# A change to a kernel

A Trainium2 kernel in Tile. Each change is traced through the code before it is run; then its result is given, and at the end why.

## The inputs

From the reference program:

~~~python
D_MODEL = 1024
BATCH = 1
SEQ = 2048
DEPTH = 2
MEM_LEN = 256
MIX_W = D_MODEL
GROUP_W = MIX_W // 4
N_FOX_HEADS = 4
N_SB_HEADS = 4
N_MLA_HEADS = 4
N_MEM_HEADS = 4
HEAD_DIM = GROUP_W // 4
MLA_Q_RANK = 256
MLA_KV_RANK = 128
MLA_NOPE = HEAD_DIM
MLA_ROPE = 32
MLA_V = GROUP_W // N_MLA_HEADS
ROPE_THETA = 10000.0
BLOCK_Q = 128
LN_EPS = 1e-5
RMS_EPS = 1e-6
FOX_FORGET_BIAS_INIT = 3.0
DEEPNORM_ALPHA = (2 * DEPTH) ** 0.25
DEEPNORM_BETA = (8 * DEPTH) ** -0.25
SPLIT_SIZES = (GROUP_W, GROUP_W, GROUP_W, N_FOX_HEADS,
               GROUP_W, GROUP_W, GROUP_W,
               MLA_Q_RANK, MLA_KV_RANK, MLA_ROPE,
               GROUP_W,
               MIX_W)
IN_COLS = sum(SPLIT_SIZES)
kernel_name = 'hybrid_fox_stickbreak_mla_memory_deepnorm'
_drawn_inputs = setup_inputs
def setup_inputs(seed: int = 0) -> dict:
    key = jax.random.key(seed)
    ks = jax.random.split(key, 18)
    f32 = jnp.float32
    nrm = lambda k, shape: jax.random.normal(k, shape, f32)
    return {
        'x': nrm(ks[0], (BATCH, SEQ, D_MODEL)),
        'mem': nrm(ks[1], (BATCH, MEM_LEN, D_MODEL)),
        'ln_in_g': 1.0 + 0.02 * nrm(ks[2], (D_MODEL,)),
        'ln_in_b': 0.02 * nrm(ks[3], (D_MODEL,)),
        'mem_ln_g': 1.0 + 0.02 * nrm(ks[4], (D_MODEL,)),
        'mem_ln_b': 0.02 * nrm(ks[5], (D_MODEL,)),
        'w_in': nrm(ks[6], (DEPTH, D_MODEL, IN_COLS)) * D_MODEL ** -0.5,
        'b_forget': FOX_FORGET_BIAS_INIT + 0.1 * nrm(ks[7], (DEPTH, N_FOX_HEADS)),
        'mla_q_norm_g': 1.0 + 0.02 * nrm(ks[8], (DEPTH, MLA_Q_RANK)),
        'w_mla_q_up': nrm(ks[9], (DEPTH, MLA_Q_RANK, N_MLA_HEADS * (MLA_NOPE + MLA_ROPE))) * MLA_Q_RANK ** -0.5,
        'mla_kv_norm_g': 1.0 + 0.02 * nrm(ks[10], (DEPTH, MLA_KV_RANK)),
        'w_mla_kv_up': nrm(ks[11], (DEPTH, MLA_KV_RANK, N_MLA_HEADS * (MLA_NOPE + MLA_V))) * MLA_KV_RANK ** -0.5,
        'w_mem_kv': nrm(ks[12], (DEPTH, D_MODEL, 2 * GROUP_W)) * D_MODEL ** -0.5,
        'w_out': nrm(ks[13], (DEPTH, MIX_W, D_MODEL)) * (MIX_W ** -0.5 * DEEPNORM_BETA),
        'ln_g': 1.0 + 0.02 * nrm(ks[14], (DEPTH, D_MODEL)),
        'ln_b': 0.02 * nrm(ks[15], (DEPTH, D_MODEL)),
    }
def setup_inputs(seed=0):
    import zlib
    import numpy as np
    out = dict(_drawn_inputs(seed))
    spreads = {}
    factors = {'mem': 3.798,
     'ln_in_g': 2.77,
     'ln_in_b': 2.906,
     'mem_ln_g': 8.0,
     'mem_ln_b': 8.0,
     'b_forget': 64.0,
     'mla_q_norm_g': 8.0,
     'w_mla_q_up': 3.846,
     'mla_kv_norm_g': 8.0,
     'w_mla_kv_up': 3.198,
     'w_mem_kv': 3.494}
    for name, (base, spread) in spreads.items():
        noise = np.random.default_rng([zlib.crc32(name.encode()), seed]).standard_normal(out[name].shape)
        drawn = base * np.exp(spread * noise) if base else spread * noise
        out[name] = __import__('jax').numpy.asarray(drawn.astype(out[name].dtype))
    for name, factor in factors.items():
        out[name] = (out[name] * factor).astype(out[name].dtype)
    return out
~~~

## The kernel

This version passes the check below. Parts that the changes do not touch are left out, as marked.

~~~python
import math
from contextlib import ExitStack
import concourse.bass as bass
import concourse.tile as tile
from concourse import mybir
from concourse.masks import make_identity
from concourse._compat import with_exitstack
F16 = mybir.dt.float16
BF16 = mybir.dt.bfloat16
F32 = mybir.dt.float32
I32 = mybir.dt.int32
AF = mybir.ActivationFunctionType
ALU = mybir.AluOpType
AX = mybir.AxisListType
D = 1024
S = 2048
DEPTH = 2
MEM = 256
P = 128
KC = D // P
NT = S // P
NCH = S // 512
LN_EPS = 1e-5
RMS_EPS = 1e-6
ALPHA = (2 * DEPTH) ** 0.25
HEAD_SCALE = 0.125
MLA_SCALE = 96.0 ** -0.5
EXPM = 0x7F800000
NEG = -1.0e38
C_Q = {"fox": 0, "sb": 772, "mem": 1956}
C_K = {"fox": 256, "sb": 1028}
C_V = {"fox": 512, "sb": 1284}
C_F, C_CQ, C_KR, C_G = 768, 1540, 1924, 2212
E20 = 2.0 ** -20
LEAST = 2.0 ** -103
NSC = 240
TOP = 2.0 ** 15
LN_TOP = 15.0 * math.log(2.0)
MEM_AT = 1
SCORE_AHEAD = {"fox": 60}
PLAN = [['lat'], ['fox0'], ['fox1'], ['mla0'], ['mla1'], ['mem0', 'sb0'], ['mem1', 'sb1']]
TURNS = {'mem': [1, 1, 1, 0, 0, 1, 0, 0]}
KCOF = {"fox": 0, "sb": 2, "mla": 4, "mem": 6}
@with_exitstack
def hybrid_kernel(ctx: ExitStack, tc: tile.TileContext, x, mem, ln_in_g, ln_in_b, mem_ln_g, mem_ln_b,
                  w_in, b_forget, mla_q_norm_g, w_mla_q_up, mla_kv_norm_g, w_mla_kv_up, w_mem_kv,
                  w_out, ln_g, ln_b, cos_t, sin_t, cs_d, out):
    nc = tc.nc
    x = x[0]
    mem = mem[0]
    out = out[0]
    def pool(name, bufs, space=None):
        if space is None:
            return ctx.enter_context(tc.tile_pool(name=name, bufs=bufs))
        return ctx.enter_context(tc.tile_pool(name=name, bufs=bufs, space=space))
    cp = pool("cp", 1)
    hp = pool("hp", NCH)
    kp = pool("kp", 5)
    vp = pool("vp", 5)
    qp = pool("qp", 2)
    stp = pool("stp", 2)
    rawp = pool("rawp", 5)
    wp = pool("wp", 6)
    ptp = pool("ptp", 2)
    sbp = pool("sbp", 8)
    phl = pool("phl", 3)
    gp = pool("gp", 3)
    op = pool("op", 1)
    smp = pool("smp", 12)
    sm2 = pool("sm2", 2)
    scp = pool("scp", 1)
    ps_s = pool("ps_s", 4, bass.MemoryType.PSUM)
    ps_o = pool("ps_o", 2, bass.MemoryType.PSUM)
    ps_p = pool("ps_p", 2, bass.MemoryType.PSUM)
    dr = pool("dr", 1, bass.MemoryType.DRAM)
    V, A, G, T = nc.vector, nc.scalar, nc.gpsimd, nc.tensor
    dma = nc.sync.dma_start
    dmaT = nc.sync.dma_start_transpose
    uid = [0]
    def nm(s):
        uid[0] += 1
        return f"{s}_{uid[0]}"
    id_bf = cp.tile([P, P], BF16, name="id_bf")
    make_identity(nc, id_bf)
    ones_bf = cp.tile([8, P], BF16, name="ones_bf")
    G.memset(ones_bf, 1.0)
    id_f = cp.tile([P, P], F32, name="id_f")
    make_identity(nc, id_f)
    masks = {}
    for kind, base in (("c", 0), ("s", -1)):
        m = cp.tile([P, P], BF16, name="mask_" + kind)
# ... lines 92 to 94 left out
    sc_all = scp.tile([P, NSC], F32, name="sc_all")
    sc_at = [0]
    def sc_tile(n=1):
        sc_at[0] += n
        assert sc_at[0] <= NSC
        return sc_all[:, sc_at[0] - n:sc_at[0]]
    def pow2(bound, n=1):
        s, u = sc_tile(n), sc_tile(n)
        V.tensor_scalar(s.bitcast(I32), bound.bitcast(I32), EXPM, EXPM, op0=ALU.bitwise_and, op1=ALU.bitwise_xor)
        V.tensor_scalar(u.bitcast(I32), bound.bitcast(I32), EXPM, None, op0=ALU.bitwise_and)
        V.tensor_scalar(u, u, 0.5, None, op0=ALU.mult)
        return s, u
    def to_bound(m):
        V.tensor_scalar(m, m, 2.0 ** -13, LEAST, op0=ALU.mult, op1=ALU.max)
    def absmax(dst, src):
        V.tensor_reduce(dst, src, axis=AX.X, op=ALU.max, apply_absolute_value=True)
    def allmax(m, n):
        e = smp.tile([P, 8], F32, name=nm("am"), tag="am", bufs=4)
        V.tensor_scalar(e[:, :n].bitcast(I32), m[:, :n].bitcast(I32), EXPM, None, op0=ALU.bitwise_and)
        ps = ps_p.tile([P, 512], F32, name=nm("pm"), tag="p")
        T.matmul(ps[0:n, 0:P], e.bitcast(BF16)[:, 1:2 * n:2], id_bf, start=True, stop=True)
        t = smp.tile([8, 2], F32, name=nm("at"), tag="at", bufs=4)
        V.tensor_reduce(t[0:n, 0:1], ps[0:n, 0:P], axis=AX.X, op=ALU.max)
        d = smp.tile([8, 8], BF16, name=nm("ad"), tag="ad", bufs=4)
        V.tensor_scalar(d[0:n, 0:n], id_bf[0:n, 0:n], t[0:n, 0:1], None, op0=ALU.mult)
        T.matmul(ps[:, P:P + n], ones_bf[0:n, :], d[0:n, 0:n], start=True, stop=True)
        return ps[:, P:P + n]
    def split(hi, lo, src, s, eng=0):
        A.activation(hi, src, AF.Copy, scale=s)
        V.scalar_tensor_tensor(lo, src, s, hi, op0=ALU.mult, op1=ALU.subtract)
    def raw_tile():
        return rawp.tile([P, 512], F32, name=nm("raw"), tag="raw")
    def wprep(groups, extra=None):
        m = smp.tile([P, 8], F32, name=nm("wm"), tag="wm", bufs=4)
        t = smp.tile([P, 2], F32, name=nm("wt"), tag="wt", bufs=4)
        raws, at = [], 0
        for g, (srcs, _) in enumerate(groups):
            own = []
            for j, src in enumerate(srcs):
                for a in range(2):
                    r = raw_tile()
                    dma(r.rearrange("p (k n) -> p k n", n=P), src[a * 512:(a + 1) * 512].rearrange("(k p) n -> p k n", p=P))
                    absmax(m[:, at:at + 1], r)
                    at += 1
                    own.append(r)
            n = 2 * len(srcs)
            V.tensor_reduce(t[:, g:g + 1], m[:, at - n:at], axis=AX.X, op=ALU.max)
            raws.append(own)
        n = len(groups)
        if extra:
            extra(t[:, n:n + 1])
            n += 1
        to_bound(t[:, :n])
        ss, us = pow2(allmax(t, n), n)
        out = []
        for g, (srcs, dst) in enumerate(groups):
            res, s = [], ss[:, g:g + 1]
            for j in range(len(srcs)):
                if dst is None:
                    w = wp.tile([P, 2, KC, P], F16, name=nm("w"), tag="w")
                    res.append(w)
                for a in range(2):
                    rv = raws[g][2 * j + a].rearrange("p (k n) -> p k n", n=P)
                    if dst is None:
                        split(w[:, 0, a * 4:a * 4 + 4], w[:, 1, a * 4:a * 4 + 4], rv, s)
                    else:
                        his, los = dst(j, 0, a), dst(j, 1, a)
                        c = 4 // len(his)
                        for i in range(len(his)):
                            split(his[i], los[i], rv[:, i * c:(i + 1) * c], s)
            out.append((res, s, us[:, g:g + 1]))
        if extra:
            out.append((ss[:, n - 1:n], us[:, n - 1:n]))
        return out
    def bound_gb(g, b, f):
        m = smp.tile([P, 8], F32, name=nm("gb"), tag="gb", bufs=4)
        absmax(m[:, 0:1], g)
        if b is None:
            V.tensor_scalar(m[:, 2:3], m[:, 0:1], f * 2.0 ** -13, LEAST, op0=ALU.mult, op1=ALU.max)
        else:
            absmax(m[:, 1:2], b)
            V.tensor_scalar(m[:, 2:3], m[:, 0:1], m[:, 1:2], f, op0=ALU.add, op1=ALU.mult)
            to_bound(m[:, 2:3])
        return pow2(m[:, 2:3])
    def rsqrt(v, n, pool=False):
        y = smp.tile([P, 8], F32, name=nm("ry"), tag="ry", bufs=4)[:, :n]
        t = smp.tile([P, 8], F32, name=nm("rt"), tag="rt", bufs=4)[:, :n]
        A.activation(y, v, AF.Sqrt)
        V.reciprocal(y, y)
        if pool:
            G.tensor_tensor(t, y, v, op=ALU.mult)
            G.tensor_tensor(t, t, y, op=ALU.mult)
            G.tensor_scalar(t, t, -0.5, 1.5, op0=ALU.mult, op1=ALU.add)
            G.tensor_tensor(v, t, y, op=ALU.mult)
            return
        V.tensor_tensor(t, y, v, op=ALU.mult)
        V.scalar_tensor_tensor(t, t, -0.5, y, op0=ALU.mult, op1=ALU.mult)
        V.scalar_tensor_tensor(v, t, 1.5, y, op0=ALU.add, op1=ALU.mult)
    def granule(name, shape=(P, 1024), dt=F32):
        return sbp.tile(list(shape), dt, name=nm(name), tag="sb")
    def load_gb(g, b, scaled=True):
        t = [granule("gb"), granule("gb")]
        for a, row in zip(t, (g, b)):
            dma(a, row.partition_broadcast(P))
        if not scaled:
            return t, None, None
        s, u = bound_gb(t[0], t[1], 32.0)
        for a in t:
            V.tensor_scalar(a, a, s, None, op0=ALU.mult)
        return t, s, u
    def layer_norm(xs, gb, spread=(), pool=False):
        n = len(xs)
        mv = smp.tile([P, 2, 4], F32, name=nm("mv"), tag="mv", bufs=4)
        for t, xt in enumerate(xs):
            st = sm2.tile([P, 2, 6], F32, name=nm("bst"), tag="bst")
            xv = xt.rearrange("p (a f) -> p a f", a=2)
            for a in range(2):
                V.bn_stats(st[:, a], xv[:, a])
            V.bn_aggr(mv[:, :, t], st)
        V.tensor_scalar(mv[:, 1, :n], mv[:, 1, :n], LN_EPS, None, op0=ALU.add)
        rsqrt(mv[:, 1, :n], n, pool)
        for t, xt in enumerate(xs):
            V.scalar_tensor_tensor(xt, xt, mv[:, 0, t:t + 1], gb[0], op0=ALU.subtract, op1=ALU.mult)
            if t in spread:
                A.activation(xt, xt, AF.Copy, scale=mv[:, 1, t:t + 1])
                G.tensor_tensor(xt, xt, gb[1], op=ALU.add)
            else:
                V.scalar_tensor_tensor(xt, xt, mv[:, 1, t:t + 1], gb[1], op0=ALU.mult, op1=ALU.add)
    def to_T(xt, dst, pool_lo):
        hi, lo, both = hl_tile(D)
        A.copy(hi, xt)
        (G if pool_lo else V).tensor_tensor(lo, xt, hi, op=ALU.subtract)
        dmaT(dst, both)
    def mm3(ps, lw, rw, first=True, last=True):
        n = len(lw)
        for k in range(n):
            (lh, ll), (rh, rl) = lw[k], rw[k]
            T.matmul(ps, lh, rh, start=(first and k == 0), stop=False)
            T.matmul(ps, lh, rl, start=False, stop=False)
            T.matmul(ps, ll, rh, start=False, stop=(last and k == n - 1))
    def stack(ps, s, dst, n=512):
        for h in range(2):
            src = ps[h * 64:(h + 1) * 64, :n]
            sh = s if isinstance(s, float) else s[h * 64:(h + 1) * 64]
            A.activation(dst[0:64, h, :n], src, AF.Copy, scale=sh)
            V.scalar_tensor_tensor(dst[64:128, h, :n], src, sh, dst[0:64, h, :n], op0=ALU.mult, op1=ALU.subtract)
    def q_stack(ps, s, dst):
        stack(ps, s, dst[:, :, 0])
        dma(dst[0:64, :, 1], dst[64:128, :, 0])
        dma(dst[64:128, :, 1], dst[0:64, :, 0])
    def wops(w):
        return [(w[:, 0, k], w[:, 1, k]) for k in range(KC)]
    memTd = dr.tile([P, 2, KC, MEM], F16, name="memTd")
    def mem_prologue():
        at = sc_at[0]
        gb, s, u = load_gb(mem_ln_g, mem_ln_b)
        sc_at[0] = at
        V.tensor_copy(mem_su[0], s)
        V.tensor_copy(mem_su[1], u)
        mt2 = ptp.tile([P, 2, KC, MEM], F16, name=nm("memT"), tag="pt")
        for t in range(2):
            xt = granule("mx")
            dma(xt, mem[t * P:(t + 1) * P])
            layer_norm([xt], gb)
            to_T(xt, mt2[:, :, :, t * P:(t + 1) * P], True)
        dma(memTd, mt2)
    def s_tile():
        return ps_s.tile([P, 512], F32, name=nm("s"), tag="s")
    def scores(kind, h, i, b, qs, ks, qr, kr):
# ... lines 264 to 266 left out
        parts = []
        with tc.high_priority(offset=SCORE_AHEAD.get(kind, 0)):
            for o in range(0, n, 512):
                c, m = 2 * b + o // 512, min(512, n - o)
                ps = s_tile()
                diag = c == i // 4
                for v in range(npass):
# ... lines 274 to 276 left out
                    else:
                        T.matmul(ps[:, :m], qr[:, h, j * P:(j + 1) * P], kr[:, c * 4:c * 4 + m // P, :], start=False, stop=last)
                if diag:
                    T.matmul(ps[:, m - P:m], id_bf, masks["s" if kind == "sb" else "c"], start=False, stop=True)
                parts.append((ps, o, m))
        return parts, n
    def pcol(pt, a, k, kb, j0):
        c1 = 16 + a * kb[1] + k
        if j0:
            return pt[:, c1, :]
        c0 = a * kb[0] + k
        return pt[:, c0:c1 + 1:c1 - c0, :]
    def hl_tile(n):
        t = phl.tile([P, 2048], F16, name=nm("hl"), tag="phl")
        return t[:, :n], t[:, n:2 * n], t[:, :2 * n]
    def emit_T(both, n, pt, j):
        dmaT(pt[:, 16 * j:16 * j + 2 * (n // P), :], both)
    def softmax_tiles(kind, h, g, qs, ks, qr, kr, fb, sc, nsc, su):
        sm = smp.tile([P, 2, 8], F32, name=nm("sm"), tag="sm", bufs=8)
        nb = g // 4 + 1
        at, n_ = [[], []], [0, 0]
        for j in range(2):
            for b in range(nb):
                parts, n = scores(kind, h, 2 * g + j, b, qs, ks, qr, kr)
                t = granule("sb")[:, :n]
                for ps, o, m in parts:
                    mx = sm[:, j, 4 + n_[j]:5 + n_[j]]
                    n_[j] += 1
                    if kind == "fox":
                        V.tensor_tensor_reduce(t[:, o:o + m], ps[:, :m], fb[b][:, o:o + m], 1.0, -3.0e38, ALU.add, ALU.max, mx)
                    else:
                        V.tensor_scalar(t[:, o:o + m], ps[:, :m], 1.0, None, op0=ALU.mult, op1=ALU.max, accum_out=mx)
                at[j].append(t)
        top = sm[:, :, 4:5]
        if n_[0] > 1:
            top = sm[:, :, 0:1]
            V.tensor_reduce(top, sm[:, :, 4:4 + n_[0]], axis=AX.X, op=ALU.max)
        V.tensor_scalar(sm[:, :, 2:3], top, nsc, LN_TOP, op0=ALU.mult, op1=ALU.add)
        col = h * 4 + 2 * (g % 2)
        for j in range(2):
            for b, t in enumerate(at[j]):
                A.activation(t, t, AF.Exp, scale=sc, bias=sm[:, j, 2:3], accum_out=su[:, b, col + j:col + j + 1])
        def half(b, pt):
            for j in range(2):
                t = at[j][b]
                n = min(1024, (2 * g + j + 1) * P - 1024 * b)
                hi, lo, both = hl_tile(n)
                A.copy(hi, t)
                G.tensor_tensor(lo, t, hi, op=ALU.subtract)
                emit_T(both, n, pt, j)
        return half
    def stick_tile(h, i, j, qs, ks, sc, nsc):
        carry = [None]
        def half(b, pt):
            parts, n = scores("sb", h, i, b, qs, ks, None, None)
            keep, w = granule("kp")[:, :n], granule("sg")[:, :n]
            for ps, o, m in parts:
                A.activation(keep[:, o:o + m], ps[:, :m], AF.Sigmoid, scale=nsc)
                A.activation(w[:, o:o + m], ps[:, :m], AF.Sigmoid, scale=sc)
            cy = TOP if carry[0] is None else carry[0]
            V.tensor_tensor_scan(keep[:, ::-1], keep[:, ::-1], keep[:, ::-1], cy, op0=ALU.mult, op1=ALU.bypass)
            G.tensor_scalar(w[:, n - 1:n], w[:, n - 1:n], cy, 1.0, op0=ALU.mult, op1=ALU.mult)
            G.tensor_tensor(w[:, :n - 1], w[:, :n - 1], keep[:, 1:n], op=ALU.mult)
            if b:
                ct = smp.tile([P, 8], F32, name=nm("cy"), tag="cy", bufs=8)
                V.tensor_copy(ct[:, 0:1], keep[:, 0:1])
                carry[0] = ct[:, 0:1]
            hi, lo, both = hl_tile(n)
            A.copy(hi, w)
            V.tensor_tensor(lo, w, hi, op=ALU.subtract)
            emit_T(both, n, pt, j)
        return half
    def gate_sig(w, u, c, hops_c):
        ps = ps_s.tile([P, 512], F32, name=nm("pg"), tag="s")
        mm3(ps, wops(w), hops_c)
        sg = gp.tile([P, 512], F32, name=nm("sg"), tag="sg")
        A.activation(sg, ps, AF.Sigmoid, scale=u)
        V.scalar_tensor_tensor(sg, ps, 2.0 ** -50, sg, op0=ALU.mult, op1=ALU.mult)
        return sg
    def gate_tanh(w, u2, c, hops_c):
        ps = ps_s.tile([P, 512], F32, name=nm("pg"), tag="s")
        mm3(ps, wops(w), hops_c)
        sg = gp.tile([P, 512], F32, name=nm("sg"), tag="sg")
        A.activation(sg, ps, AF.Tanh, scale=u2)
        V.scalar_tensor_tensor(sg, sg, 1.0, ps, op0=ALU.add, op1=ALU.mult)
        return sg
    def norm_gate(sg, su, nb):
        if nb == 2:
            V.tensor_tensor(su[:, 0], su[:, 0], su[:, 1], op=ALU.add)
        V.reciprocal(su[:, 0], su[:, 0])
        rx = stp.tile([P, 4, 2, 64], F32, name=nm("rx"), tag="hilo")
        A.activation(rx, su[:, 0].rearrange("p (h t o) -> p t h o", h=2, o=1).broadcast_to([P, 4, 2, 64]),
                     AF.Copy, scale=2.0 ** -36)
        rb = ps_o.tile([P, 512], F32, name=nm("rb"), tag="o")
        for t in range(4):
            T.transpose(rb[:, t * P:(t + 1) * P], rx[:, t].rearrange("p h d -> p (h d)"), id_f)
        V.tensor_tensor(sg, sg, rb, op=ALU.mult)
    def half_sum(o, og, h):
        own, other = (o[h * 64:(h + 1) * 64], o[64 - h * 64:128 - h * 64])
        dst = og[h * 64:(h + 1) * 64]
        A.copy(dst, other)
        V.tensor_tensor(dst, own, dst, op=ALU.add)
    def emit_g(og, sg, dst):
        G.tensor_tensor(og, og, sg, op=ALU.mult)
        for u in range(2):
            src = og[:, u * 256:(u + 1) * 256]
            gh = op.tile([P, 2, 256], F16, name=nm("gh"), tag="gh")
            A.copy(gh[:, 0], src)
            G.tensor_tensor(gh[:, 1], src, gh[:, 0], op=ALU.subtract)
            dma(dst[:, :, u * 256:(u + 1) * 256], gh)
    def layer(l, hT, s_h, u_h, ah):
        gd = dr.tile([KC, P, 2, S], F16, name=f"gd{l}")
        fds = dr.tile([2, 2, S], F32, name=f"fds{l}")
        ctd = dr.tile([NCH, P, 3, 2, 512], F16, name=f"ctd{l}")
        krd = dr.tile([P, NT, P], F16, name=f"krd{l}")
        fd = dr.tile([4, S], F32, name=f"fd{l}")
        fld = dr.tile([4, S], F32, name=f"fld{l}")
        U_G = sc_tile(8)
        W = w_in[l]
        info = {}
        def hops(c, kcs=range(KC)):
            return [(hT[c][:, 0, k, :], hT[c][:, 1, k, :]) for k in kcs]
        def htile(c, t):
            return [(hT[c][:, 0, k, t * P:(t + 1) * P], hT[c][:, 1, k, t * P:(t + 1) * P]) for k in range(KC)]
        def S_of(s, u, s_x, u_x):
            S_, U_ = sc_tile(), sc_tile()
            V.tensor_scalar(S_, s, s_x, E20, op0=ALU.mult, op1=ALU.mult)
            V.tensor_scalar(U_, u, u_x, 2.0 ** 20, op0=ALU.mult, op1=ALU.mult)
            return S_, U_
        def latent():
# ... lines 407 to 414 left out
            for k in range(0, KC, 2):
                for a in range(2):
                    if k < 4:
                        if k % 4 == 0:
                            w4 = wp.tile([P, 4, 512], F16, name=nm("w"), tag="w")
                            for i in range(0, 4, 2):
                                wl[k + i, a] = w4[:, i:i + 2, :420]
                    else:
                        w2 = (kp, vp)[a].tile([P, 2, 512], F16, name=nm("w"), tag="kv"[a])
                        wl[k, a] = w2[:, :, :420]
            def lat_w(o):
                return lambda j, a, b: [wl[k, a][:, :, o + j * P:o + (j + 1) * P] for k in range(4 * b, 4 * b + 4, 2)]
# ... lines 427 to 440 left out
            V.tensor_scalar(u_f, u4, u_h, None, op0=ALU.mult)
            info["lat"] = (s_cq, u_cq, s_ck, u_ck, S_kr, U_kr)
            yield
            for c in range(NCH):
                raws = [granule("craw", (P, 2, 384)) for _ in range(2)]
                raw = [raws[t // 2][:, t % 2] for t in range(4)]
                kf = op.tile([P, 4, 36], F32, name=nm("kf"), tag="kf", bufs=2)
                ss = smp.tile([P, 8], F32, name=nm("ss"), tag="ss", bufs=4)
                for t in range(4):
                    ps = ps_s.tile([P, 512], F32, name=nm("pl"), tag="s")
                    for o, e in (((0, 256), (256, 420)) if l == 0 and c == 0 else ((0, 420),)):
                        mm3(ps[:, o:e], htile(c, t), [(a[:, o:e], b2[:, o:e]) for a, b2 in lops])
                    A.copy(raw[t], ps[:, :384])
                    A.copy(kf[:, t], ps[:, 384:420])
                    junk = stp.tile([P, 256], F32, name=nm("junk"), tag="hilo")
                    A.activation(junk, ps[:, 0:256], AF.Square, scale=uu[:, 0:1], accum_out=ss[:, 2 * t:2 * t + 1])
# ... lines 457 to 464 left out
                cT = ptp.tile([P, 3, 2, 512], F16, name=nm("cT"), tag="pt")
                for t in range(4):
# ... lines 467 to 470 left out
                    hl = phl.tile([P, 3, 2, P], F16, name=nm("chl"), tag="phl")
# ... lines 472 to 477 left out
                kt = phl.tile([P, 4, P], F16, name=nm("krt"), tag="phl")
                x1, x2 = kf[:, :, 0:16], kf[:, :, 16:32]
                cst = op.tile([P, 2, 4, 16], F32, name=nm("cst"), tag="gh")
                dma(cst[:, 0], cos_t[:, 4 * c:4 * c + 4])
                dma(cst[:, 1], sin_t[:, 4 * c:4 * c + 4])
                cb, sb_ = cst[:, 0], cst[:, 1]
                rt = stp.tile([P, 4, 4, 16], F32, name=nm("rrt"), tag="hilo")
                V.tensor_tensor(rt[:, :, 0], x1, cb, op=ALU.mult)
                V.tensor_tensor(rt[:, :, 1], x2, sb_, op=ALU.mult)
                V.tensor_tensor(rt[:, :, 2], x1, sb_, op=ALU.mult)
                V.tensor_tensor(rt[:, :, 3], x2, cb, op=ALU.mult)
                V.tensor_tensor(rt[:, :, 0], rt[:, :, 0], rt[:, :, 1], op=ALU.subtract)
                V.tensor_tensor(rt[:, :, 1], rt[:, :, 2], rt[:, :, 3], op=ALU.add)
                rr = rt[:, :, 0:2].rearrange("p t a d -> p t (a d)")
                A.activation(kt[:, :, 0:32], rr, AF.Copy, scale=E20)
                V.scalar_tensor_tensor(kt[:, :, 64:96], rr, E20, kt[:, :, 0:32], op0=ALU.mult, op1=ALU.subtract)
                V.tensor_copy(kt[:, :, 32:64], kt[:, :, 0:32])
                V.tensor_copy(kt[:, :, 96:128], kt[:, :, 64:96])
                krT = phl.tile([P, 4, P], F16, name=nm("krT"), tag="phl")
                dmaT(krT, kt.rearrange("p t d -> p (t d)"))
                dma(krd[:, 4 * c:4 * c + 4], krT)
                pf = ps_s.tile([P, 512], F32, name=nm("pf"), tag="s")
                for t in range(4):
                    T.transpose(pf[0:4, t * P:(t + 1) * P], kf[:, t, 32:36], id_f)
                fl = stp.tile([4, 512], F32, name=nm("fl"), tag="hilo")
                A.activation(fl, pf[0:4], AF.Copy, scale=u_f[0:4])
                dma(fld[:, c * 512:(c + 1) * 512], fl)
                yield
        def mla_up(p):
# ... lines 507 to 512 left out
            m = smp.tile([P, 8], F32, name=nm("wm"), tag="wm", bufs=4)
# ... lines 514 to 517 left out
            w = wp.tile([P, 2048], F16, name=nm("w"), tag="w")
# ... lines 519 to 540 left out
        def mla_chunk(c, wq, wk, a_n, a_r, qs):
            cT = []
            for b in range(3):
                t = raw_tile().bitcast(F16).rearrange("p (a s) -> p a s", a=2)
                dma(t, ctd[c, :, b])
                cT.append((t[:, 0], t[:, 1]))
            ps = ps_p.tile([P, 512], F32, name=nm("pk"), tag="p")
            mm3(ps, [(wk[:, 0, 0], wk[:, 1, 0])], cT[2:])
            kst = kp.tile([P, 2, 512], F16, name=nm("k"), tag="k")
            stack(ps, E20, kst)
            ps = ps_p.tile([P, 512], F32, name=nm("pq"), tag="p")
# ... lines 552 to 555 left out
            ps = ps_p.tile([P, 512], F32, name=nm("pr"), tag="p")
            mm3(ps, [(wq[:, 0, k, 128:256], wq[:, 1, k, 128:256]) for k in range(2)], cT[:2])
            V.tensor_tensor(cs, ps, cs, op=ALU.mult)
            rr = stp.tile([64, 512], F32, name=nm("rr"), tag="hilo")
            V.tensor_tensor(rr, cs[0:64], cs[64:128], op=ALU.add)
            qr = wp.tile([P, 2, 512], F16, name=nm("qr"), tag="w")
# ... lines 562 to 567 left out
            ps = ps_p.tile([P, 512], F32, name=nm("pv"), tag="p")
# ... lines 569 to 572 left out
        def v_evac(ps):
            vt = vp.tile([P, 4, 2, P], F16, name=nm("v"), tag="v")
            src = ps.rearrange("p (a d) -> p a d", d=64)
            dv = vt.rearrange("p t h d -> p (t h) d")
            A.activation(dv[:, :, 0:64], src, AF.Copy, scale=E20)
            V.scalar_tensor_tensor(dv[:, :, 64:128], src, E20, dv[:, :, 0:64], op0=ALU.mult, op1=ALU.subtract)
            return vt
        def forget():
            f_all = ptp.tile([4, S], F32, name=nm("fall"), tag="pt")
            dma(f_all, fld)
            bf = scp.tile([4, 1], F32, name=nm("bf"), tag=nm("bf"))
            dma(bf, b_forget[l].rearrange("(h o) -> h o", o=1))
            A.activation(f_all, f_all, AF.Identity, bias=bf)
            t = ptp.tile([4, S], F32, name=nm("ft"), tag="pt")
            A.activation(t, f_all, AF.Abs)
            A.activation(t, t, AF.Exp, scale=-1.0)
            A.activation(t, t, AF.Ln, bias=1.0)
            V.scalar_tensor_tensor(f_all, f_all, 0.0, t, op0=ALU.min, op1=ALU.subtract)
            V.tensor_tensor_scan(f_all, f_all, f_all, 0.0, op0=ALU.add, op1=ALU.bypass)
            dma(fd, f_all)
        U_V = [None] * KC
        u_g8 = sc_tile(8)
        pending = []
        def flush():
            while pending:
                pending.pop(0)()
        def gate_src(kc):
            return [W[:, C_G + kc * P:C_G + (kc + 1) * P]], None
        def gate_w(kc, made):
            (w,), s, u = made
            V.tensor_scalar(u_g8[:, kc:kc + 1], u, u_h, None, op0=ALU.mult)
            u2 = sc_tile()
            V.tensor_scalar(u2, u_g8[:, kc:kc + 1], 0.5, None, op0=ALU.mult)
            return w, u2
        def pair(kind, p):
# ... lines 608 to 615 left out
            else:
                if kind == "mem":
                    srck, srcv = w_mem_kv[l][:, p * P:(p + 1) * P], w_mem_kv[l][:, 256 + p * P:256 + (p + 1) * P]
                    sx, ux = mem_su
# ... lines 620 to 633 left out
            if kind == "fox":
# ... lines 635 to 638 left out
                f2 = stp.tile([32, P], F32, name=nm("f2"), tag="hilo")
# ... lines 640 to 642 left out
            if kind == "mem":
# ... lines 644 to 647 left out
                ps = ps_s.tile([P, 512], F32, name=nm("pk"), tag="s")
                mm3(ps[:, :MEM], wops(wk), mo)
                km = kp.tile([P, 2, 512], F16, name=nm("k"), tag="k")
                stack(ps, E20, km, MEM)
                vm = vp.tile([P, 4, 2, P], F16, name=nm("v"), tag="v")
                ps = ps_s.tile([P, 512], F32, name=nm("pv"), tag="s")
# ... lines 654 to 659 left out
            wg, u2 = gate_w(kc, gate_made)
            yield
            for c in range(NCH):
                qs = qp.tile([P, 2, 2, 512], F16, name=nm("q"), tag="q")
                qr = None
                if kind == "mla":
                    kst, qr, vt = mla_chunk(c, wq, wk, a_n, a_r, qs)
                    ks.append(kst)
                    vs.append(vt)
                else:
                    if kind != "mem":
                        ps = ps_p.tile([P, 512], F32, name=nm("pk"), tag="p")
                        mm3(ps, wops(wk), hops(c))
                        kst = kp.tile([P, 2, 512], F16, name=nm("k"), tag="k")
                        stack(ps, E20, kst)
                        ks.append(kst)
                    ps = ps_p.tile([P, 512], F32, name=nm("pq"), tag="p")
                    mm3(ps, wops(wq), hops(c))
                    q_stack(ps, E20, qs)
                    if kind != "mem":
                        ps = ps_p.tile([P, 512], F32, name=nm("pv"), tag="p")
                        for t in range(4):
                            mm3(ps[:, t * P:(t + 1) * P], htile(c, t), wops(wv))
                        vs.append(v_evac(ps))
                if kind == "sb":
                    sg = gate_sig(wg, u_g8[:, kc:kc + 1], c, hops(c))
                else:
                    sg = gate_tanh(wg, u2, c, hops(c))
                flush()
                og = op.tile([P, 512], F32, name=nm("og"), tag="og", bufs=2)
                su = None
                if kind != "sb":
                    su = smp.tile([P, 2, 8], F32, name=nm("su"), tag="su", bufs=4)
                for h in range(2):
                    o = ps_o.tile([P, 512], F32, name=nm("o"), tag="o")
                    if kind == "mem":
                        sm = sm2.tile([P, 8], F32, name=nm("smm"), tag="smm")
# ... lines 697 to 702 left out
                        for u in range(2):
                            psv = pss[u].rearrange("p (j k) -> p j k", j=2)
                            V.tensor_reduce(sm[:, 2 * u:2 * u + 2], psv, axis=AX.X, op=ALU.max)
                            V.tensor_scalar(sm[:, 4 + 2 * u:6 + 2 * u], sm[:, 2 * u:2 * u + 2], nsc, LN_TOP,
                                            op0=ALU.mult, op1=ALU.add)
                            for j in range(2 * u, 2 * u + 2):
                                A.activation(pe[:, j], psv[:, j % 2], AF.Exp, scale=sc, bias=sm[:, 4 + j:5 + j],
                                             accum_out=su[:, 0, h * 4 + j:h * 4 + j + 1])
                        hl = phl.tile([P, 2, 4, MEM], F16, name=nm("hl"), tag="phl")
                        A.copy(hl[:, 0], pe)
                        G.tensor_tensor(hl[:, 1], pe, hl[:, 0], op=ALU.subtract)
                        pt = granule("pt", (P, 2, 4, 2, P), F16)
                        dmaT(pt.rearrange("p a j k q -> p (a j k) q"), hl.rearrange("p a j n -> p (a j n)"))
                        for n, (a, k) in enumerate(((0, 0), (1, 0), (1, 1), (0, 1))):
                            r0, r1 = (64 * k, 64 * k + 64) if a else (0, 128)
                            T.matmul(o[r0:r1], vm[:, k, h, 0:r1 - r0], pt[:, a, :, k, :], start=(n == 0), stop=(n == 3))
                        half_sum(o, og, h)
                        continue
                    fb = []
                    if kind == "fox":
                        for b in range(c // 2 + 1):
                            n = min(1024, (c + 1) * 512 - 1024 * b)
                            f = granule("fb")
                            dma(f[:, :n], fds[p, h:h + 1, b * 1024:b * 1024 + n].partition_broadcast(P))
                            fb.append(f)
                    for g in (2 * c, 2 * c + 1):
                        nb = (2 * g + 1) // 8 + 1
                        halves = []
                        if kind == "sb":
                            for j in range(2):
                                halves.append(stick_tile(h, 2 * g + j, j, qs, ks, sc, nsc))
                        else:
                            halves.append(softmax_tiles(kind, h, g, qs, ks, qr, kr, fb, sc, nsc, su))
                        nk = 2 * g + 2
                        oc = (g % 2) * 256
                        bs = list(range(nb - 1, -1, -1)) if kind == "sb" else list(range(nb))
                        seq = []
                        for b in bs:
                            kk = range(8 * b, min(nk, 8 * b + 8))
                            seq.append([(1, k) for k in kk] + [(0, k) for k in kk])
                        full = (0, 8 * bs[0])
                        seq[0].remove(full)
                        seq[0].insert(0, full)
                        total, n = sum(len(q) for q in seq), 0
                        for b, sq in zip(bs, seq):
                            pt = ptp.tile([P, 32, P], F16, name=nm("pt"), tag="pt")
# ... lines 749 to 752 left out
                                j0 = 0 if k <= 2 * g else 1
                                r0, r1 = (64 * (k % 2), 64 * (k % 2) + 64) if a else (0, 128)
                                n += 1
                                T.matmul(o[r0:r1, oc + j0 * P:oc + 256], vs[k // 4][:, k % 4, h, 0:r1 - r0],
                                         pcol(pt, a, k % 8, kb, j0),
                                         start=(n == 1), stop=(n == total))
                    half_sum(o, og, h)
                def epilogue(c=c, og=og, sg=sg, su=su):
                    if su is not None:
                        norm_gate(sg, su, 2 if kind != "mem" and c >= 2 else 1)
                    emit_g(og, sg, gd[kc, :, :, c * 512:(c + 1) * 512])
                pending.append(epilogue)
                yield
        def out_proj():
            mx = smp.tile([P, 2, 8], F32, name=nm("wmx"), tag="wmx", bufs=1)
            for k in range(KC):
                for a in range(2):
                    r = raw_tile()
                    dma(r, w_out[l][k * P:(k + 1) * P, a * 512:(a + 1) * 512])
                    absmax(mx[:, a, k:k + 1], r)
            V.tensor_tensor(mx[:, 0], mx[:, 0], mx[:, 1], op=ALU.max)
            yield
            for kc in range(KC):
                V.tensor_scalar(U_G[:, kc:kc + 1], U_V[kc], u_g8[:, kc:kc + 1], 2.0 ** 35, op0=ALU.mult, op1=ALU.mult)
# ... lines 777 to 783 left out
            for k in range(KC):
                if k < 4:
                    if k % 2 == 0:
                        w2 = ptp.tile([P, 2, 2, D], F16, name=nm("wo"), tag="pt")
# ... lines 788 to 790 left out
                for a in range(2):
                    r = raw_tile()
                    dma(r, w_out[l][k * P:(k + 1) * P, a * 512:(a + 1) * 512])
                    split(w[:, 0, a * 512:(a + 1) * 512], w[:, 1, a * 512:(a + 1) * 512], r, fk[:, k:k + 1])
                wo.append(w)
            last = l == DEPTH - 1
            if last:
                gb = load_gb(ln_g[l], ln_b[l], False)[0]
                info["out"] = None
            else:
                o_at, sc_at[0] = sc_at[0], 16
                gb, s_n, u_n = load_gb(ln_g[l], ln_b[l])
                al = alpha_of(u_n)
                assert sc_at[0] <= 32
                sc_at[0] = o_at
                hTn = [None] * NCH
                ahn = dr.tile([S, D], F32, name=f"ah{l + 1}")
                info["out"] = (hTn, s_n, u_n, ahn)
            yield
            def load_gc(c2):
                gc = []
                for a in range(2):
                    for u in range(2):
                        t = (kp, vp)[u].tile([P, 4, 256], F16, name=nm("gc"), tag="kv"[u])
                        dma(t, gd[u * 4:u * 4 + 4, :, a, c2 * 256:(c2 + 1) * 256].rearrange("k p t -> p k t"))
                        gc.append(t)
                return gc[:2], gc[2:]
            for c2 in range(NT // 2):
                gc, ys = load_gc(c2), []
                for t in range(2):
# ... lines 821 to 823 left out
                    for n in range(2):
# ... lines 825 to 831 left out
                        V.scalar_tensor_tensor(yv, ps, u_o, yv, op0=ALU.mult, op1=ALU.add)
                    ys.append(yt)
                    if last:
                        layer_norm([yt], gb)
                        dma(out[ts_, :], yt)
                if not last:
                    layer_norm(ys, gb)
                    for t in range(2):
                        start_h(ys[t], 2 * c2 + t, hTn, pool_lo=True)
                if not last:
                    for t in range(2):
                        finish_h(ys[t], 2 * c2 + t, al, ahn)
                if c2 % 2:
                    yield
        proj = out_proj()
        def start(gi):
            gens = [latent() if g == "lat" else pair(g[:-1], int(g[-1])) for g in PLAN[gi]]
            final = gi == len(PLAN) - 1
            if final:
                next(proj)
            for g in gens:
                next(g)
            return gens
        norm = input_norm() if l == 0 else None
        if norm:
            next(norm)
        coming = start(0)
        for gi in range(len(PLAN)):
            gens, coming = coming, None
            turns = TURNS.get(PLAN[gi][0][:-1], list(range(len(gens))) * NCH)
            for at, g in enumerate(turns):
                if norm:
                    next(norm, None)
                next(gens[g])
            if gi + 1 < len(PLAN) and coming is None:
                coming = start(gi + 1)
            if l == 0 and gi == MEM_AT:
                mem_prologue()
        next(proj)
        flush()
        for _ in proj:
            pass
        return info["out"]
    def alpha_of(u):
        al = sc_tile()
        V.tensor_scalar(al, u, ALPHA, None, op0=ALU.mult)
        return al
    def start_h(yt, tt, hTn, pool_lo=False):
        c, j = tt // 4, tt % 4
        if j == 0:
            hTn[c] = hp.tile([P, 2, KC, 512], F16, name=nm("hT"), tag="hT")
        to_T(yt, hTn[c][:, :, :, j * P:(j + 1) * P], pool_lo)
    def finish_h(yt, tt, al, ahn):
        A.activation(yt, yt, AF.Copy, scale=al)
        dma(ahn[tt * P:(tt + 1) * P, :], yt)
    gb_in, s_h, u_h = load_gb(ln_in_g, ln_in_b)
    al_in = alpha_of(u_h)
    mem_su = (sc_tile(), sc_tile())
    hT = [None] * NCH
    ah = dr.tile([S, D], F32, name="ah0")
    def input_norm():
        for c in range(NCH):
            for t2 in range(2 * c, 2 * c + 2):
                xs = [granule("xt") for _ in range(2)]
                for t in range(2):
                    dma(xs[t], x[(2 * t2 + t) * P:(2 * t2 + t + 1) * P, :])
                layer_norm(xs, gb_in, (1,), True)
                for t in range(2):
                    start_h(xs[t], 2 * t2 + t, hT, pool_lo=True)
                for t in range(2):
                    finish_h(xs[t], 2 * t2 + t, al_in, ah)
            yield
    for l in range(DEPTH):
        sc_at[0] = 32
# ... lines 906 to 908 left out
_INS = ['x', 'mem', 'ln_in_g', 'ln_in_b', 'mem_ln_g', 'mem_ln_b', 'w_in', 'b_forget', 'mla_q_norm_g',
        'w_mla_q_up', 'mla_kv_norm_g', 'w_mla_kv_up', 'w_mem_kv', 'w_out', 'ln_g', 'ln_b']
_OUTS = [((1, 2048, 1024), 'float32')]
def _rope_tables():
    import numpy as np
    half = 16
    inv = (10000.0 ** (-np.arange(half) / half)).astype(np.float32)
    ang = np.arange(S, dtype=np.float32)[:, None] * inv[None, :]
    cos = np.cos(ang.astype(np.float64)).astype(np.float32)
    sin = np.sin(ang.astype(np.float64)).astype(np.float32)
    tok = lambda a: np.ascontiguousarray(a.reshape(NT, P, half).transpose(1, 0, 2))
    c2 = np.concatenate([cos, cos], axis=1).T
    s2 = np.concatenate([-sin, sin], axis=1).T
    return tok(cos), tok(sin), np.ascontiguousarray(np.concatenate([c2, c2, s2, s2], axis=0))
def kernel(**inputs):
# ... lines 924 to 932 left out
    for name, a in named:
        arrays[name] = a
        args.append(nc.dram_tensor(name, a.shape, _mybir.dt.from_np(a.dtype), kind="ExternalInput").ap())
    for i, (shape, dtype) in enumerate(_OUTS):
        dt = _mybir.dt.from_np(_np.dtype(dtype))
        args.append(nc.dram_tensor(f"out_{i}_dram", shape, dt, kind="ExternalOutput").ap())
# ... lines 939 to 944 left out
~~~

## The check

Each version is built for the chip and then run in the instruction-level simulator with its race detector on. The run must end, and the outputs must be finite and agree with the reference within bounds. A version can fail by a data race, a semaphore race, a deadlock, NaN or inf, wrong values, a read of memory that it has not written, or a refusal by the build. The simulator fills memory that was never written with NaN and refuses most reads of bytes that still belong to an earlier tile. Tile gives a tile its slot at its first write; tiles of one tag take their slots in the order in which the code first writes them, while other ready work may be reordered; a deadlock over slots is found when the kernel is built.

## Change 1, to the kernel above

~~~diff
--- before.py
+++ after.py
@@ -39,7 +39,7 @@
 MEM_AT = 1
 SCORE_AHEAD = {"fox": 60}
 PLAN = [['lat'], ['fox0'], ['fox1'], ['mla0'], ['mla1'], ['mem0', 'sb0'], ['mem1', 'sb1']]
-TURNS = {'mem': [1, 1, 1, 0, 0, 1, 0, 0]}
+TURNS = {'mem': [1] * 10 + [1, 1, 1, 0] + [1, 1, 0] * 3 + [1] + [1, 0] * 8}
 KCOF = {"fox": 0, "sb": 2, "mla": 4, "mem": 6}
 @with_exitstack
 def hybrid_kernel(ctx: ExitStack, tc: tile.TileContext, x, mem, ln_in_g, ln_in_b, mem_ln_g, mem_ln_b,
@@ -62,9 +62,9 @@
     rawp = pool("rawp", 5)
     wp = pool("wp", 6)
     ptp = pool("ptp", 2)
-    sbp = pool("sbp", 8)
+    sbp = pool("sbp", 9)
     phl = pool("phl", 3)
-    gp = pool("gp", 3)
+    gp = pool("gp", 2)
     op = pool("op", 1)
     smp = pool("smp", 12)
     sm2 = pool("sm2", 2)
@@ -109,13 +109,13 @@
     def absmax(dst, src):
         V.tensor_reduce(dst, src, axis=AX.X, op=ALU.max, apply_absolute_value=True)
     def allmax(m, n):
-        e = smp.tile([P, 8], F32, name=nm("am"), tag="am", bufs=4)
+        e = smp.tile([P, 8], F32, name=nm("am"), tag="am", bufs=2)
         V.tensor_scalar(e[:, :n].bitcast(I32), m[:, :n].bitcast(I32), EXPM, None, op0=ALU.bitwise_and)
         ps = ps_p.tile([P, 512], F32, name=nm("pm"), tag="p")
         T.matmul(ps[0:n, 0:P], e.bitcast(BF16)[:, 1:2 * n:2], id_bf, start=True, stop=True)
-        t = smp.tile([8, 2], F32, name=nm("at"), tag="at", bufs=4)
+        t = smp.tile([8, 2], F32, name=nm("at"), tag="at", bufs=2)
         V.tensor_reduce(t[0:n, 0:1], ps[0:n, 0:P], axis=AX.X, op=ALU.max)
-        d = smp.tile([8, 8], BF16, name=nm("ad"), tag="ad", bufs=4)
+        d = smp.tile([8, 8], BF16, name=nm("ad"), tag="ad", bufs=2)
         V.tensor_scalar(d[0:n, 0:n], id_bf[0:n, 0:n], t[0:n, 0:1], None, op0=ALU.mult)
         T.matmul(ps[:, P:P + n], ones_bf[0:n, :], d[0:n, 0:n], start=True, stop=True)
         return ps[:, P:P + n]
@@ -126,7 +126,7 @@
         return rawp.tile([P, 512], F32, name=nm("raw"), tag="raw")
     def wprep(groups, extra=None):
         m = smp.tile([P, 8], F32, name=nm("wm"), tag="wm", bufs=4)
-        t = smp.tile([P, 2], F32, name=nm("wt"), tag="wt", bufs=4)
+        t = smp.tile([P, 2], F32, name=nm("wt"), tag="wt", bufs=2)
         raws, at = [], 0
         for g, (srcs, _) in enumerate(groups):
             own = []
@@ -167,7 +167,7 @@
             out.append((ss[:, n - 1:n], us[:, n - 1:n]))
         return out
     def bound_gb(g, b, f):
-        m = smp.tile([P, 8], F32, name=nm("gb"), tag="gb", bufs=4)
+        m = smp.tile([P, 8], F32, name=nm("gb"), tag="gb", bufs=2)
         absmax(m[:, 0:1], g)
         if b is None:
             V.tensor_scalar(m[:, 2:3], m[:, 0:1], f * 2.0 ** -13, LEAST, op0=ALU.mult, op1=ALU.max)
@@ -177,8 +177,8 @@
             to_bound(m[:, 2:3])
         return pow2(m[:, 2:3])
     def rsqrt(v, n, pool=False):
-        y = smp.tile([P, 8], F32, name=nm("ry"), tag="ry", bufs=4)[:, :n]
-        t = smp.tile([P, 8], F32, name=nm("rt"), tag="rt", bufs=4)[:, :n]
+        y = smp.tile([P, 8], F32, name=nm("ry"), tag="ry", bufs=2)[:, :n]
+        t = smp.tile([P, 8], F32, name=nm("rt"), tag="rt", bufs=2)[:, :n]
         A.activation(y, v, AF.Sqrt)
         V.reciprocal(y, y)
         if pool:
@@ -204,7 +204,7 @@
         return t, s, u
     def layer_norm(xs, gb, spread=(), pool=False):
         n = len(xs)
-        mv = smp.tile([P, 2, 4], F32, name=nm("mv"), tag="mv", bufs=4)
+        mv = smp.tile([P, 2, 4], F32, name=nm("mv"), tag="mv", bufs=2)
         for t, xt in enumerate(xs):
             st = sm2.tile([P, 2, 6], F32, name=nm("bst"), tag="bst")
             xv = xt.rearrange("p (a f) -> p a f", a=2)
@@ -292,7 +292,7 @@
     def emit_T(both, n, pt, j):
         dmaT(pt[:, 16 * j:16 * j + 2 * (n // P), :], both)
     def softmax_tiles(kind, h, g, qs, ks, qr, kr, fb, sc, nsc, su):
-        sm = smp.tile([P, 2, 8], F32, name=nm("sm"), tag="sm", bufs=8)
+        sm = smp.tile([P, 2, 8], F32, name=nm("sm"), tag="sm", bufs=6)
         nb = g // 4 + 1
         at, n_ = [[], []], [0, 0]
         for j in range(2):
@@ -338,7 +338,7 @@
             G.tensor_scalar(w[:, n - 1:n], w[:, n - 1:n], cy, 1.0, op0=ALU.mult, op1=ALU.mult)
             G.tensor_tensor(w[:, :n - 1], w[:, :n - 1], keep[:, 1:n], op=ALU.mult)
             if b:
-                ct = smp.tile([P, 8], F32, name=nm("cy"), tag="cy", bufs=8)
+                ct = smp.tile([P, 8], F32, name=nm("cy"), tag="cy", bufs=4)
                 V.tensor_copy(ct[:, 0:1], keep[:, 0:1])
                 carry[0] = ct[:, 0:1]
             hi, lo, both = hl_tile(n)
@@ -444,7 +444,7 @@
             for c in range(NCH):
                 raws = [granule("craw", (P, 2, 384)) for _ in range(2)]
                 raw = [raws[t // 2][:, t % 2] for t in range(4)]
-                kf = op.tile([P, 4, 36], F32, name=nm("kf"), tag="kf", bufs=2)
+                kf = op.tile([P, 4, 36], F32, name=nm("kf"), tag="kf", bufs=1)
                 ss = smp.tile([P, 8], F32, name=nm("ss"), tag="ss", bufs=4)
                 for t in range(4):
                     ps = ps_s.tile([P, 512], F32, name=nm("pl"), tag="s")
@@ -685,6 +685,7 @@
                     sg = gate_sig(wg, u_g8[:, kc:kc + 1], c, hops(c))
                 else:
                     sg = gate_tanh(wg, u2, c, hops(c))
+                yield
                 flush()
                 og = op.tile([P, 512], F32, name=nm("og"), tag="og", bufs=2)
                 su = None
@@ -717,6 +718,7 @@
                             r0, r1 = (64 * k, 64 * k + 64) if a else (0, 128)
                             T.matmul(o[r0:r1], vm[:, k, h, 0:r1 - r0], pt[:, a, :, k, :], start=(n == 0), stop=(n == 3))
                         half_sum(o, og, h)
+                        yield
                         continue
                     fb = []
                     if kind == "fox":
@@ -756,13 +758,16 @@
                                 T.matmul(o[r0:r1, oc + j0 * P:oc + 256], vs[k // 4][:, k % 4, h, 0:r1 - r0],
                                          pcol(pt, a, k % 8, kb, j0),
                                          start=(n == 1), stop=(n == total))
-                    half_sum(o, og, h)
+                            if (g, b) == (2 * c + 1, bs[-1]):
+                                half_sum(o, og, h)
+                            yield
                 def epilogue(c=c, og=og, sg=sg, su=su):
                     if su is not None:
                         norm_gate(sg, su, 2 if kind != "mem" and c >= 2 else 1)
                     emit_g(og, sg, gd[kc, :, :, c * 512:(c + 1) * 512])
                 pending.append(epilogue)
-                yield
+                if kind in ("mem", "sb"):
+                    flush()
         def out_proj():
             mx = smp.tile([P, 2, 8], F32, name=nm("wmx"), tag="wmx", bufs=1)
             for k in range(KC):
@@ -858,11 +863,16 @@
         coming = start(0)
         for gi in range(len(PLAN)):
             gens, coming = coming, None
-            turns = TURNS.get(PLAN[gi][0][:-1], list(range(len(gens))) * NCH)
-            for at, g in enumerate(turns):
-                if norm:
+            if norm:
+                for _ in range(NCH):
                     next(norm, None)
-                next(gens[g])
+                    next(gens[0])
+            turns = TURNS.get(PLAN[gi][0][:-1])
+            for g in turns or []:
+                next(gens[g], None)
+            for g in gens:
+                for _ in g:
+                    pass
             if gi + 1 < len(PLAN) and coming is None:
                 coming = start(gi + 1)
             if l == 0 and gi == MEM_AT:
~~~

### Trace

1. The diff in order.
 - `TURNS['mem']` becomes a longer list of generator turns.
 - `sbp` goes from 8 to 9 slots of 4096 B (tag sb). `gp` goes from 3 to 2 slots of 2048 B (tag sg).
 - In `smp`, am, at, ad, wt, gb, ry, rt and mv go from 4 to 2 slots, sm from 8 to 6, and cy from 8 to 4. In `op`, kf goes from 2 to 1.
 - `pair` gains a `yield` after the gate, a `yield` per mem head, and a `yield` per key block `b`. `half_sum` moves into the `b` loop under a condition. The chunk-end `yield` goes, and mem and sb call `flush()` there instead.
 - The driver runs `norm` with `gens[0]` NCH times, then the turns, then exhausts every generator.

2. Count of yields. For sb, `nb = (2 * g + 1) // 8 + 1` is 1 for g=0..3 and 2 for g=4..7. Chunks 0 and 1 give 1 + 2·2 = 5 yields each; chunks 2 and 3 give 1 + 2·4 = 9 each. The total is 28. For mem it is gate, h0, h1 = 3 per chunk, 12 in all. The new list has 10+3+6+1+8 = 28 ones and 1+3+8 = 12 zeros. After exactly that many turns, the code after the last yield (epilogue and flush) is run by `for _ in g: pass`.

3. The driver in layer 0. `norm` is a generator object and stays truthy after it is exhausted, so `next(gens[0])` runs four times in every group, not only in `lat`. Latent has its first yield in `start` and then exactly four, so no StopIteration escapes. Fox and mla have 28 yields and mem has 12. For groups 5 and 6 of layer 0, mem therefore runs four turns before sb begins. Its later surplus turns go through `next(gens[g], None)`, which is harmless. Layers 0 and 1 thus have different interleavings, and both need the slot checks.

4. Does `gp` with 2 slots deadlock? In fox and mla, chunk c+1 writes its sg at the gate, then after the yield `flush()` runs the epilogue of chunk c: two live, and the old one is released before a third. Entering group 5, the epilogue of mla1 chunk 3 is pending, so one is live.
 - Layer 1: sb chunk 0 writes sg (two live); the second 1-turn resumes sb at `flush()`, which frees mla1's. Mem does not reach its first gate until turn 14.
 - Layer 0: mem chunk 0 writes sg (two live); its second turn flushes mla1's.
 - From there each of mem and sb appends its epilogue and flushes before its next gate, so each holds at most one. Middle trip, layer 1: after ones 11 to 13, sb chunk 2 holds one and mem chunk 0 takes the other; at sb's 19th yield mem's next resume flushes chunk 0 before chunk 1's gate; sb's 20th does the same for chunk 2.
 - Group 6 starts with nothing pending. The maximum is two, so the release always precedes the third first write in code order.

5. The other tiles now held across yields.
 - og (2 slots): fox and mla flush before the next og is written; mem and sb hold one each.
 - qs (2 slots): one per generator, and sb chunk 3's qs comes after chunk 2's last scores.
 - ks and vs (5 slots): four sb chunks plus km or vm.
 - wp (6 slots): sb keeps wq, wk, wv and wg (4) and mem keeps wq and wg (2); the mem wk and wv are last read in mem's setup, which the code places before sb's setup.
 - cy (4 slots): at b=1, tiles j=0 and j=1 each make one `ct`, read at b=0 one turn later; two live.
 - fb (sbp): two fox granules are held across yields, with at most four score granules; 6 of 9.

6. PSUM tag o, 2 slots. sb's `o` now stays open over several turns, for example between g=4 b=1 and b=0. A mem turn meanwhile writes its own `o` and frees it in `half_sum`, all before yielding. Mem's epilogue then takes `rb` from the same tag: sb's `o` plus `rb` is two, since mem's `o` is already read. sb's epilogue has `su` None and takes no rb. When mla1's epilogue is flushed, no other `o` is open.

 Can mem's `start=` clear sb's partial sums? The Trainium skill's PSUM page says `first_mm` clears bits over the bank holding the output. Two live tiles occupy separate banks, because PSUM tiles are padded to a bank, so it cannot reach sb's.

7. Is `half_sum` moved to the right trip? It sits in the `for b, sq` body after the matmuls. With g = 2c+1 and b = `bs[-1]` (0 for sb, nb-1 otherwise) it fires once per head, after the matmul with `stop=(n == total)`. Both column halves are then complete: oc=0 came from g=2c. The data of the first half survives the second group's start, as that clears bits, not data.

8. Fewer `smp` and `kf` slots. Each of am, at, ad, gb, ry, rt, mv, wt and sm has its last read inside the call that wrote it, in the printed lines. `kf` is read last by the transposes of its own chunk, before the next chunk's `A.copy(kf...)`. One slot serialises the chunks without a cycle.

9. Epilogue closures. `epilogue(c=c, og=og, sg=sg, su=su)` binds per chunk, and `kc` and `kind` belong to the pair that made it, so a flush from the other generator writes the right `gd` block. `out_proj` reads `gd` only after `flush()`, and all epilogues have been issued by then.

10. Space, in bytes per partition with 32 B padding, from the printed tiles:
 - cp 1536, hp 65536, kp 10240, vp 10240, qp 8192, stp 4096, rawp 10240: 110080.
 - wp 24576, ptp 16384, sbp 36864, phl 12288, gp 4096: 204288.
 - op 576+1024+4096 = 5696: 209984.
 - smp 1600, sm2 192, scp 960+64: 212800.

 Growth is 4096−2048−576−768 = 704. The SBUF page of the Trainium skill leaves about 208 KiB, so less than 200 B remain. Small tiles in the omitted lines of `latent` and `mla_up` could consume that; those lines are not visible and are not guessed at. Nothing printed exceeds the limit.

11. Operands: no new instruction kind appears and no engine assignment changes; only positions and slot counts do. Semaphores come from Tile.

12. Weighing. No printed line gives a slot cycle, a misplaced read or a stale value in either layer's interleaving. The riskiest access is sg in two slots with mem and sb interleaved; it is closed by `if kind in ("mem", "sb"): flush()` before the next gate. The remaining exposure is the small SBUF margin, less than 200 B, a possible build refusal. The forecast is a pass.

Verdict before the run: it passes the check (chance of passing: 84 in 100).

### Result

The version passed the check. It also gave the right result on a Trainium2 chip.

## Why change 1 passed

A near version deadlocked:

~~~text
DeadlockException: Deadlock detected!
Tile raw_2006_11659 (needed by I-11660, InstDMACopy from kernel.py::136) is waiting for a slot of tag 'raw' of pool 'rawp' (bufs=5); all of that tag's slots are held by raw_1993_11617, raw_1994_11620, raw_1995_11624, raw_1996_11627, raw_2005_11656.
Tile sg_1595_9338 (needed by I-9339, InstActivation from kernel.py::353) is waiting for a slot of tag 'sg' of pool 'gp' (bufs=2); all of that tag's slots are held by sg_1567_9022, sg_1587_9148.
Tile og_1649_9714 (needed by I-9826, InstTensorCopy from kernel.py::377) is waiting for a slot of tag 'og' of pool 'op' (bufs=2); all of that tag's slots are held by og_1568_9025, og_1600_9360.
[cut]
~~~

From that version to this one:

~~~diff
--- before.py
+++ after.py
@@ -593,8 +593,8 @@
         U_V = [None] * KC
         u_g8 = sc_tile(8)
-        pending = {}
-        def flush(at):
-            while pending.get(at):
-                pending[at].pop(0)()
+        pending = []
+        def flush():
+            while pending:
+                pending.pop(0)()
         def gate_src(kc):
             return [W[:, C_G + kc * P:C_G + (kc + 1) * P]], None
@@ -687,5 +687,5 @@
                     sg = gate_tanh(wg, u2, c, hops(c))
                 yield
-                flush(kind == "mem")
+                flush()
                 og = op.tile([P, 512], F32, name=nm("og"), tag="og", bufs=2)
                 su = None
@@ -766,5 +766,7 @@
                         norm_gate(sg, su, 2 if kind != "mem" and c >= 2 else 1)
                     emit_g(og, sg, gd[kc, :, :, c * 512:(c + 1) * 512])
-                pending.setdefault(kind == "mem", []).append(epilogue)
+                pending.append(epilogue)
+                if kind in ("mem", "sb"):
+                    flush()
         def out_proj():
             mx = smp.tile([P, 2, 8], F32, name=nm("wmx"), tag="wmx", bufs=1)
@@ -877,6 +879,5 @@
                 mem_prologue()
         next(proj)
-        for at in (False, True):
-            flush(at)
+        flush()
         for _ in proj:
             pass
~~~

The riskiest spot is tag sg with 2 slots while mem and sb interleave. The rule, from the code and the build message: an epilogue that frees a slot must not have to wait behind tiles that need it. Here `if kind in ("mem", "sb"): flush()` runs each epilogue at chunk end, before that generator's next gate, and the shared `pending` lets whichever resumes first finish mla1's. In layer 0 mem's fourth turn frees chunk 0's sg before writing chunk 1's.

The near version left mem's epilogue until after its next gate, under its own key. Counting names, sg_1567 and sg_1587 are likely mem chunks 0 and 1, and the waiting sg_1595 sb chunk 0. Mem chunk 0's epilogue was then deferred to mem's fifth turn, after thirteen sb turns. Its `rb` stands in tag o behind sb chunk 1's o tiles, whose `half_sum` needs og_1649. That waits for og_1568, held likely by the same mem epilogue, or og_1600, whose epilogue needs sg_1595. The message does not name this whole cycle; the raw wait looks like a consequence. The build found it, so nothing reached a chip. The passing version also ran correctly on the chip.

The trace in hindsight. The forecast was right. Step 4 decided it: it walked both layers' turn orders, found at most two sg live, and named the chunk-end flush; step 6 added the o and `rb` pair. Its counts hold on recount: 28 and 12 yields, 704 B of growth, 212800 B in total with less than 200 B left. Step 10 left open small tiles in the omitted lines of `latent` and `mla_up`; the pass settles that the build fits. Step 5 on wp rests partly on omitted setup lines of `pair`, which the build also accepted.

To carry over. When generators sharing small tile pools are interleaved, count live tiles at each turn for every turn order actually run, and check that each deferred epilogue comes before the next first write needing its slot, including tiles such as `rb` that the epilogue itself allocates.
